# A change to a kernel

A Trainium2 kernel in Tile. Each change is traced through the code before it is run; then its result is given, and at the end why.

## The inputs

From the reference program:

~~~python
D_MODEL = 1024
BATCH = 1
SEQ = 2048
DEPTH = 1
CTX_LEN = 256
GRID_W = 64
N_MIXERS = 4
BRANCH_W = D_MODEL // 2
MIX_W = N_MIXERS * BRANCH_W
HEAD_DIM = 64
N_HEADS_A = BRANCH_W // HEAD_DIM
A_CONV = 4
RG_C = 8.0
B_CONV = 3
C_CONV = 31
POOL_WINDOWS = (2, 4, 8, 16)
POOL_GROUP = BRANCH_W // len(POOL_WINDOWS)
N_IN_SLOTS = 11
IN_W = N_IN_SLOTS * BRANCH_W
RMS_EPS = 1e-6
LN_EPS = 1e-5
kernel_name = "hybrid_parallel_group_flow_backbone"
_drawn_inputs = setup_inputs
def setup_inputs(seed: int = 0) -> dict:
    key = jax.random.key(seed)
    ks = jax.random.split(key, 26)
    f32 = jnp.float32
    nrm = lambda k, shape, s: jax.random.normal(k, shape, f32) * s
    u = jax.random.uniform(ks[12], (DEPTH, 2, BRANCH_W), f32, minval=0.9, maxval=0.999)
    pa = u ** (1.0 / RG_C)
    a_lam = jnp.log(pa) - jnp.log1p(-pa)
    return {
        "x": nrm(ks[0], (BATCH, SEQ, D_MODEL), 1.0),
        "c": nrm(ks[1], (BATCH, D_MODEL), 1.0),
        "ctx": nrm(ks[2], (BATCH, CTX_LEN, D_MODEL), 1.0),
        "c_ctx": nrm(ks[3], (D_MODEL,), 1.0),
        "mod_w": nrm(ks[4], (DEPTH, D_MODEL, 3 * D_MODEL), 0.5 * D_MODEL ** -0.5),
        "mod_b": nrm(ks[5], (DEPTH, 3 * D_MODEL), 0.02),
        "norm_g": 1.0 + nrm(ks[6], (DEPTH, D_MODEL), 0.05),
        "w_in": nrm(ks[7], (DEPTH, D_MODEL, IN_W), D_MODEL ** -0.5),
        "w_out": nrm(ks[8], (DEPTH, MIX_W, D_MODEL), MIX_W ** -0.5),
        "a_conv": nrm(ks[9], (DEPTH, 2, A_CONV, BRANCH_W), A_CONV ** -0.5),
        "a_wr": nrm(ks[10], (DEPTH, 2, N_HEADS_A, HEAD_DIM, HEAD_DIM), HEAD_DIM ** -0.5),
        "a_br": nrm(ks[11], (DEPTH, 2, BRANCH_W), 0.1),
        "a_wi": nrm(ks[13], (DEPTH, 2, N_HEADS_A, HEAD_DIM, HEAD_DIM), HEAD_DIM ** -0.5),
        "a_bi": nrm(ks[14], (DEPTH, 2, BRANCH_W), 0.1),
        "a_lam": a_lam,
        "b_conv": nrm(ks[15], (DEPTH, B_CONV, BRANCH_W), B_CONV ** -0.5),
        "c_conv": nrm(ks[16], (DEPTH, C_CONV, BRANCH_W), C_CONV ** -0.5),
        "c_ln_g": 1.0 + nrm(ks[17], (DEPTH, BRANCH_W), 0.05),
        "c_ln_b": nrm(ks[18], (DEPTH, BRANCH_W), 0.02),
        "c_pw": nrm(ks[19], (DEPTH, BRANCH_W, BRANCH_W), BRANCH_W ** -0.5),
        "c_pw_b": nrm(ks[20], (DEPTH, BRANCH_W), 0.02),
        "d_w": nrm(ks[21], (DEPTH, len(POOL_WINDOWS), POOL_GROUP, POOL_GROUP), POOL_GROUP ** -0.5),
        "d_b": nrm(ks[22], (DEPTH, len(POOL_WINDOWS), POOL_GROUP), 0.02),
        "d_scale": 1.0 + nrm(ks[23], (DEPTH, BRANCH_W), 0.1),
        "final_g": 1.0 + nrm(ks[24], (D_MODEL,), 0.05),
    }
def setup_inputs(seed=0):
    import zlib
    import numpy as np
    out = dict(_drawn_inputs(seed))
    spreads = {}
    factors = {'ctx': 200.0,
     'a_br': 8.0,
     'a_bi': 5.6,
     'c_ln_g': 22.802,
     'c_ln_b': 55.519,
     'c_pw_b': 41.663,
     'd_b': 8.0,
     'd_scale': 6.321,
     'c_ctx': 2.73}
    for name, (base, spread) in spreads.items():
        noise = np.random.default_rng([zlib.crc32(name.encode()), seed]).standard_normal(out[name].shape)
        drawn = base * np.exp(spread * noise) if base else spread * noise
        out[name] = __import__('jax').numpy.asarray(drawn.astype(out[name].dtype))
    for name, factor in factors.items():
        out[name] = (out[name] * factor).astype(out[name].dtype)
    return out
~~~

## The kernel

This version passes the check below. Parts that the changes do not touch are left out, as marked.

~~~python
from contextlib import ExitStack
import concourse.bass as bass
import concourse.tile as tile
from concourse import mybir
from concourse.masks import make_identity
from concourse._compat import with_exitstack
F32 = mybir.dt.float32
F32R = mybir.dt.float32r
AF = mybir.ActivationFunctionType
ALU = mybir.AluOpType
MUL, ADD, SUB = ALU.mult, ALU.add, ALU.subtract
P = 128
T = 2048
D = 1024
TC = 256
W = 512
NK = D // P
NQ = W // P
NB = T // 512
GW = 64
GR = T // GW
WINS = (2, 4, 8, 16)
RG_C = 8.0
RMS_EPS = 1e-6
LN_EPS = 1e-5
R_C, R_CK, R_MODB, R_NG, R_ACONV, R_BR, R_BI, R_LAM, R_BCONV, R_CCONV = 0, 2, 4, 10, 12, 20, 22, 24, 26, 29
R_LNG, R_LNB, R_PWB, R_DB, R_DSC, R_ALL = 60, 61, 62, 63, 64, 65
R_EARLY = 12
URGENT = 1000000
JOBS = (
# ... lines 31 to 33 left out
VA, ZA, BB, BC, BV, ZB, CA, CG, ZC, DV, ZD = range(11)
# ... lines 35 to 39 left out
):
    nc = tc.nc
    PSUM = bass.MemoryType.PSUM
    const = ctx.enter_context(tc.tile_pool(name="const", bufs=1))
    big = ctx.enter_context(tc.tile_pool(name="big", bufs=4))
    mid = ctx.enter_context(tc.tile_pool(name="mid", bufs=3))
    wst_p = ctx.enter_context(tc.tile_pool(name="wst", bufs=2))
    wp = ctx.enter_context(tc.tile_pool(name="wp", bufs=3))
    lru_p = ctx.enter_context(tc.tile_pool(name="lru", bufs=4))
    acc_p = ctx.enter_context(tc.tile_pool(name="acc", bufs=1))
    zp = ctx.enter_context(tc.tile_pool(name="zp", bufs=3))
    bp = ctx.enter_context(tc.tile_pool(name="bp", bufs=2))
    sm = ctx.enter_context(tc.tile_pool(name="sm", bufs=2))
    dram = ctx.enter_context(tc.tile_pool(name="dram", bufs=1, space=bass.MemoryType.DRAM))
    pm = ctx.enter_context(tc.tile_pool(name="pm", bufs=4, space=PSUM))
    pa = ctx.enter_context(tc.tile_pool(name="pa", bufs=2, space=PSUM))
    pg = ctx.enter_context(tc.tile_pool(name="pg", bufs=2, space=PSUM))
    def l4(name, dt=F32, shape=(P, 1024)):
        return lru_p.tile(list(shape), dt, tag="l4", name=name)
    def z2(name, shape=(P, 512)):
        return zp.tile(list(shape), F32, tag="z2", name=name)
    def b2(name):
        return bp.tile([P, 512], F32, tag="b2", name=name)
    def mid_t(name, shape, dt=F32):
        return mid.tile(list(shape), dt, tag="mid", name=name)
    def main_ps(name):
        return pm.tile([P, 512], F32, tag="pm", name=name)
    def aux_ps(name):
        return pa.tile([P, 512], F32, tag="pa", name=name)
    def gate_ps(name):
        return pg.tile([P, 512], F32, tag="pg", name=name)
    def follow(later, earlier, reason):
        dep = mybir.DependencyInfo(mybir.DependencyClass.NoSync, mybir.DependencyReason.DATA)
        tc.add_manual_dep(later.ins, earlier.ins.name, dep, reason=reason)
    def split(hi, lo, src, sub=None):
        nc.scalar.activation(hi, src, AF.Copy)
        (sub or nc.vector).tensor_tensor(lo, src, hi.bitcast(F32), op=SUB)
    rows1 = z2("rows1", shape=(R_EARLY, W))
    for eng, r, n, src in (
        (nc.scalar, R_C, 2, c.rearrange("b (h w) -> (b h) w", w=W)),
        (nc.scalar, R_CK, 2, c_ctx.rearrange("(h w) -> h w", w=W)),
        (nc.gpsimd, R_MODB, 6, mod_b.rearrange("l (h w) -> (l h) w", w=W)),
        (nc.gpsimd, R_NG, 2, norm_g.rearrange("l (h w) -> (l h) w", w=W)),
    ):
        with tc.high_priority(offset=3 * URGENT):
            eng.dma_start(rows1[r : r + n, :], src)
    modw_t = [big.tile([P, NK, D], F32, tag="big", name=f"modw{part}") for part in range(2)]
    def load_modw(kk):
        for part in (1, 0):
            e = part * D + 256 * kk
            nc.sync.dma_start(
                modw_t[part][:, :, 256 * kk : 256 * kk + 256],
                mod_w[0, :, e : e + 256].rearrange("(k p) e -> p k e", p=P),
            )
    xs = [[l4(f"xt{i}") for i in range(4)]]
    def load_x(b):
        for i in range(4):
            nc.sync.dma_start(xs[b][i], x[0, (4 * b + i) * P : (4 * b + i + 1) * P, :])
    with tc.high_priority(offset=2 * URGENT):
# ... lines 99 to 102 left out
    ident = const.tile([P, P], F32, name="ident")
    with tc.high_priority(offset=3 * URGENT):
        make_identity(nc, ident)
    onesm = const.tile([P, P], F32R, name="onesm")
    nc.scalar.activation(onesm, ident, AF.Copy, bias=1.0 / W, scale=0.0)
    fixed = const.tile([P, 4], F32, name="fixed")
# ... lines 109 to 111 left out
    pt = const.tile([P, NQ, R_ALL], F32, name="pt")
    def par(r, q):
        return pt[:, q, r : r + 1]
    def transpose_rows(rows, r0, n):
        ps = aux_ps("pps")
        for q in range(NQ):
            nc.tensor.transpose(ps[:, q * P : q * P + n], rows[:, q * P : (q + 1) * P], ident[:n, :n])
        nc.vector.tensor_copy(pt[:, :, r0 : r0 + n], ps.rearrange("p (q n) -> p q n", n=P)[:, :, :n])
    with tc.high_priority(offset=3 * URGENT):
        transpose_rows(rows1, 0, R_EARLY)
    sc = const.tile([P, NK, 2], F32, name="sc")
    schl = const.tile([P, NK, 4], F32R, name="schl")
    pick = const.tile([4, 2], F32, name="pick")
    nc.vector.tensor_tensor(pick, ident[:4, 0:2], ident[:4, 2:4], op=ADD)
    modw_hl = big.tile([P, 2, 2, NK, 256], F32R, tag="big", name="modwhl")
    gk = const.tile([P, NK], F32, name="gk")
    mb = const.tile([P, 24], F32, name="mb")
    with tc.high_priority(offset=3 * URGENT):
# ... lines 130 to 135 left out
    mod = const.tile([P, 3, NK, 2], F32, name="mod")
    smul = const.tile([P, NK, 2], F32, name="smul")
    def mod_products(which, w, acc):
        nc.vector.tensor_scalar(acc, w(0), sc[:, 0, which : which + 1], None, op0=MUL)
        for k in range(1, NK):
            nc.vector.scalar_tensor_tensor(acc, w(k), sc[:, k, which : which + 1], acc, op0=MUL, op1=ADD)
    def mod_sums(part, e0, n, which, acc):
        ps = aux_ps("modps")
        for e in range(n):
            nc.tensor.matmul(ps[:, 2 * e : 2 * e + 2], lhsT=acc[:, e * P : (e + 1) * P], rhs=ones2, start=True, stop=True)
        m = part * NK + e0
        nc.vector.tensor_tensor(mod[:, part, e0 : e0 + n, which], ps[:, : 2 * n : 2], mb[:, m : m + n], op=ADD)
    def mod_scale(s, which):
        return nc.vector.scalar_tensor_tensor(smul[:, s, which], mod[:, 1, s, which], 1.0, gk[:, s], op0=ADD, op1=MUL)
    mod_end = [None]
    def modulation_pair(kk):
        cols = slice(256 * kk, 256 * kk + 256)
        ps = aux_ps("modps")[:4, :]
# ... lines 154 to 175 left out
        for w in range(2):
            mod_end[0] = mod_scale(slice(2 * kk, 2 * kk + 2), w)
    def mod_tile(part, e, which, acc, ws):
        n = NK // len(ws)
        for i, t in enumerate(ws):
            r, col = i * n * P, part * D + e * P
            nc.sync.dma_start(t, mod_w[0, r : r + n * P, col : col + P].rearrange("(k p) e -> p k e", p=P))
        mod_products(which, lambda k: ws[k // n][:, k % n, :], acc)
    def prepare(xs, which, dst, junk, first=None):
        n = len(xs)
        ss = sm.tile([P, 2, 4], F32, tag="ss", name="ss")
        rs = sm.tile([P, 4], F32, tag="rs", name="rs")
# ... lines 188 to 194 left out
        ss = ss[:, 0, :], ss[:, 1, :]
        nc.vector.tensor_tensor(ss[0][:, :n], ss[0][:, :n], ss[1][:, :n], op=ADD)
        ss = ss[0]
# ... lines 198 to 226 left out
    def prepare_block(b, xs, first=None):
        t = big.tile([P, NK, 2, 512], F32R, tag="big", name=f"hb{b}")
        prepare(
            xs, 0, lambda kk: (t[:, 2 * kk : 2 * kk + 2, 0, :], t[:, 2 * kk : 2 * kk + 2, 1, :]),
            lambda i, u: t[:, 2 * i + u, u, :] if b > 0 else gate_ps("xsq"), first,
        )
        hb.append(t)
    def load_w(slot, q, spare=False, sub=None):
        col = slot * W + q * P
        res = []
        with tc.high_priority(offset=URGENT):
            for hf in range(2):
                ws = wst_p.tile([P, 4, P], F32, tag="wst", name="ws")
                r = hf * 512
                nc.sync.dma_start(ws, w_in[0, r : r + 512, col : col + P].rearrange("(k p) e -> p k e", p=P))
                if spare and hf == 1:
                    both = acc_p.tile([P, 2, 4, P], F32R, tag="acc", name="whl")
                    wh, wl = both[:, 0], both[:, 1]
                else:
                    wh = wp.tile([P, 4, P], F32R, tag="wh", name="wh")
                    wl = wp.tile([P, 4, P], F32R, tag="wl", name="wl")
                split(wh, wl, ws, sub)
                res.append((wh, wl))
        return res
    def passes(w, k):
        wh, wl = w[k // 4]
        return ((wh[:, k % 4, :], 0), (wh[:, k % 4, :], 1), (wl[:, k % 4, :], 0))
    def project(slot, q, evac):
        w = load_w(slot, q)
        for pr in range(2):
            ps = [main_ps(f"ps{slot}_{q}_{2 * pr + u}") for u in range(2)]
            for k in range(NK):
                for n, (wk, part) in enumerate(passes(w, k)):
                    for u in range(2):
                        nc.tensor.matmul(
                            ps[u], lhsT=wk, rhs=hb[2 * pr + u][:, k, part, :],
                            start=(k == 0 and n == 0), stop=(k == NK - 1 and n == 2),
                        )
            with tc.high_priority(offset=URGENT):
                for u in range(2):
                    evac(2 * pr + u, ps[u])
    def project_two(jobs, before=lambda b: None):
        ws = [load_w(slot, q, j == 1, nc.gpsimd if len(hb) == 1 else None) for j, (slot, q, _) in enumerate(jobs)]
        for b in range(NB):
            before(b)
            for j, (slot, q, evac) in enumerate(jobs):
                ps = main_ps(f"ps{slot}_{q}_{b}")
                for k in range(NK):
                    for n, (wk, part) in enumerate(passes(ws[j], k)):
                        nc.tensor.matmul(
                            ps, lhsT=wk, rhs=hb[b][:, k, part, :],
                            start=(k == 0 and n == 0), stop=(k == NK - 1 and n == 2),
                        )
                with tc.high_priority(offset=URGENT):
                    evac(b, ps)
    st = const.tile([P, NQ, 2], F32, name="st")
    lasts = const.tile([P, NQ, 2], F32, name="lasts")
    def gate_weights(q):
        gw = bp.tile([P, 4, P], F32, tag="b2", name="gw")
        nc.gpsimd.memset(gw, 0.0)
        for g, src in enumerate((a_wr, a_wi)):
            for hh in range(2):
                s = slice(hh * 64, hh * 64 + 64)
                nc.sync.dma_start(
                    gw[s, :, s].rearrange("p (n g) o -> p n g o", g=2)[:, :, g, :],
                    src[0, :, 2 * q + hh].rearrange("n i o -> i n o"),
                )
        return gw
    def split_gate_weights(q):
        gh = sm.tile([P, 4, P], F32R, tag="gwh", name="gwh", bufs=1)
        gl = sm.tile([P, 4, P], F32R, tag="gwl", name="gwl", bufs=1)
        split(gh, gl, gate_weights(q))
        return gh, gl
    last_act = [None]
    def lru_block(v, base, n, q, d, gw, init, tile4):
        w0 = R_ACONV + 4 * d
        o = base if d == 0 else base + 3
        xc = tile4("xc")
        nc.vector.tensor_scalar(xc, v[:, o : o + n], par(w0, q), None, op0=MUL)
        for k in range(1, 4):
            nc.vector.scalar_tensor_tensor(xc, v[:, o + k : o + k + n], par(w0 + k, q), xc, op0=MUL, op1=ADD)
        if n == TC:
            terms = ((gw, xc),)
        else:
            xh, xl = tile4("xh", F32R), tile4("xl", F32R)
            split(xh, xl, xc)
            terms = ((gw[0], xh), (gw[0], xl), (gw[1], xh))
        sig = []
        for g, bias in ((1, R_BI + d), (0, R_BR + d)):
            pss = []
            for u in range(0, n, 512):
                m = min(512, n - u)
                ps = gate_ps("gps")[:, :m]
                for i, (w, xx) in enumerate(terms):
                    nc.tensor.matmul(
                        ps, lhsT=w[:, 2 * d + g, :], rhs=xx[:, u : u + m], start=(i == 0), stop=(i == len(terms) - 1)
                    )
                pss.append((u, m, ps))
            dst = tile4("gate")
            for u, m, ps in pss:
                nc.scalar.activation(dst[:, u : u + m], ps, AF.Sigmoid, bias=par(bias, q))
            sig.append(dst)
        ig, r = sig
        a = tile4("a")
        nc.scalar.activation(a, r, AF.Exp, scale=nsp8[:, q, d : d + 1])
        nc.scalar.activation(r, r, AF.Tanh, scale=sp8[:, q, d : d + 1])
        nc.vector.tensor_tensor(ig, ig, xc, op=MUL)
        nc.scalar.activation(xc, a, AF.Square)
        nc.vector.scalar_tensor_tensor(xc, xc, 1.0, r, op0=ADD, op1=MUL)
        last_act[0] = nc.scalar.activation(xc, xc, AF.Sqrt)
        nc.vector.tensor_tensor(ig, ig, xc, op=MUL)
        if d == 0:
            nc.vector.tensor_tensor_scan(xc, a, ig, init, op0=MUL, op1=ADD)
        else:
            nc.vector.tensor_tensor_scan(xc[:, ::-1], a[:, ::-1], ig[:, ::-1], init, op0=MUL, op1=ADD)
        return xc
    def dram_t(name):
        return [dram.tile([P, 1024], F32, name=f"{name}_{pr}", tag=f"{name}_{pr}") for pr in range(2)]
    y_d = {(g, q): dram_t(f"y{g}{q}") for g in "abcd" for q in range(NQ)}
    dv_d = [dram_t(f"dv{q}") for q in range(NQ)]
    u_d = [dram_t(f"u{q}") for q in range(NQ)]
    PARTS = {
        (0, 0): ("a11", "s2", "s3", "s4"), (0, 1): ("a12", "s4"),
        (1, 0): ("s1", "s2", "s3", "s4"), (1, 1): ("a22", "s1", "s2", "s4"),
    }
    cat_d = {
        (name, h): dram.tile([P, 4, 8, P], F32, name=f"cat{name}{h}", tag=f"cat{name}{h}")
        for name in ("a11", "a12", "a22", "s1", "s2", "s3", "s4") for h in range(2)
    }
    begun = set()
    def to_cat(b, ch, y):
        second = ch < 4 or ch >= 12
        j = (ch if ch < 4 else ch - 8) if second else ch - 4
        for name in PARTS[b // 2, int(second)]:
            key = (name, b % 2, j)
            nc.gpsimd.dma_start(
                cat_d[name, b % 2][:, :, j, :], y.rearrange("p (i t) -> p i t", t=P),
                **({"accum_op": ADD} if key in begun else {}),
            )
            begun.add(key)
    def gated(g, q):
        ch = 4 * "abcd".index(g) + q
        def one(b, ps):
            sz = z2("sz")
            nc.scalar.activation(sz, ps, AF.Silu)
            if g == "c":
                nc.gpsimd.dma_start(y_d[g, q][b // 2][:, 512 * (b % 2) : 512 * (b % 2 + 1)], sz)
                return
            yt = z2("yt")
            nc.sync.dma_start(yt, y_d[g, q][b // 2][:, 512 * (b % 2) : 512 * (b % 2 + 1)])
            nc.vector.tensor_tensor(sz, sz, yt, op=MUL)
            to_cat(b, ch, sz)
        return one
    def c_slots(q):
        v = mid_t("vc", (P, T + 30))
        nc.gpsimd.memset(v[:, 0:15], 0.0)
        nc.gpsimd.memset(v[:, T + 15 : T + 30], 0.0)
        def ev_g(b, ps):
            nc.scalar.activation(v[:, 15 + 512 * b : 15 + 512 * (b + 1)], ps, AF.Sigmoid)
        def ev_a(b, ps):
            s = v[:, 15 + 512 * b : 15 + 512 * (b + 1)]
            nc.vector.tensor_tensor(s, ps, s, op=MUL)
        return v, ev_g, ev_a
    def c_conv31(v, q):
        for pr in range(2):
            o = 1024 * pr
            acc = acc_p.tile([P, 1024], F32, tag="acc", name="cacc")
            nc.vector.tensor_scalar(acc, v[:, o : o + 1024], par(R_CCONV, q), None, op0=MUL)
            for k in range(1, 31):
                nc.vector.scalar_tensor_tensor(acc, v[:, o + k : o + k + 1024], par(R_CCONV + k, q), acc, op0=MUL, op1=ADD)
            nc.gpsimd.dma_start(u_d[q][pr], acc)
    def group_c(q):
        v, ev_g, ev_a = c_slots(q)
        project(CG, q, ev_g)
        project(CA, q, ev_a)
        c_conv31(v, q)
    with tc.high_priority(offset=URGENT):
        prepare_block(0, xs[0], modulation_pair)
    def mid_pair():
        xm = [mid_t(f"xm{i}", (P, 2, D)) for i in range(2)]
        return [xm[i // 2][:, i % 2, :] for i in range(4)]
    xs.append(mid_pair())
    load_x(1)
    xs.append([l4(f"xt{i}") for i in range(4)])
    load_x(2)
    xs.append(mid_pair())
    load_x(3)
    def next_block(b):
        if b > 0:
            with tc.high_priority(offset=URGENT):
                prepare_block(b, xs[b])
    v0, ev_g, ev_a = c_slots(0)
    project_two([(CG, 0, ev_g), (CA, 0, ev_a)], next_block)
    rows2 = z2("rows2", shape=(R_ALL - R_EARLY, W))
    for r, n, src in (
        (R_ACONV, 8, a_conv.rearrange("l n k w -> (l n k) w")), (R_BR, 2, a_br.rearrange("l n w -> (l n) w")),
        (R_BI, 2, a_bi.rearrange("l n w -> (l n) w")), (R_LAM, 2, a_lam.rearrange("l n w -> (l n) w")),
# ... lines 424 to 426 left out
    ):
        nc.sync.dma_start(rows2[r - R_EARLY : r - R_EARLY + n, :], src)
    transpose_rows(rows2, R_EARLY, R_ALL - R_EARLY)
    lam = pt[:, :, R_LAM : R_LAM + 2]
    sp8 = const.tile([P, NQ, 2], F32, name="sp8")
    nsp8 = const.tile([P, NQ, 2], F32, name="nsp8")
    softplus = const.tile([P, 3, NQ, 2], F32, name="softplus")
    l1, l2, l3 = (softplus[:, i] for i in range(3))
    nc.scalar.activation(l1, lam, AF.Abs)
    nc.scalar.activation(l1, l1, AF.Exp, scale=-1.0)
    nc.vector.tensor_scalar(l2, l1, 2.0, None, op0=ADD)
    nc.vector.reciprocal(l2, l2)
    nc.vector.tensor_tensor(l1, l1, l2, op=MUL)
    nc.vector.tensor_tensor(l2, l1, l1, op=MUL)
    nc.vector.memset(l3, 1.0 / 19.0)
    for n in (17, 15, 13, 11, 9, 7, 5, 3, 1):
        nc.vector.tensor_tensor(l3, l3, l2, op=MUL)
        nc.vector.tensor_scalar(l3, l3, 1.0 / n, None, op0=ADD)
    nc.vector.tensor_tensor(l3, l3, l1, op=MUL)
    nc.vector.tensor_scalar(l2, lam, -1.0, 0.0, op0=MUL, op1=ALU.max)
    nc.vector.scalar_tensor_tensor(l3, l3, 2.0, l2, op0=MUL, op1=ADD)
    nc.vector.tensor_scalar(sp8, l3, RG_C, None, op0=MUL)
    nc.vector.tensor_scalar(nsp8, l3, -RG_C, None, op0=MUL)
    def context():
        def ctx_tiles():
            t = l4("lctx", shape=(P, 4, TC))
            it = iter(range(4))
            return lambda name: t[:, next(it), :]
        ct = [l4(f"ct{i}") for i in range(2)]
        for i in range(2):
            nc.sync.dma_start(ct[i], ctx_in[0, i * P : (i + 1) * P, :])
        hc = [mid_t(f"hc{i}", (P, 4, 2, TC), F32R) for i in range(2)]
        def dst(kk):
            t = hc[kk // 2][:, 2 * (kk % 2) : 2 * (kk % 2) + 2]
            return t[:, :, 0, :], t[:, :, 1, :]
        with tc.high_priority(offset=URGENT):
            prepare(ct, 1, dst, lambda i, u: gate_ps("xsq"))
        vx = []
        for q in range(NQ):
            w = load_w(VA, q)
            if q % 2 == 0:
                vx.append(l4("vctx", shape=(P, 2, 6 + TC)))
                nc.gpsimd.memset(vx[-1], 0.0)
            ps = aux_ps("psc")[:, :TC]
            for k in range(NK):
                for n, (wk, part) in enumerate(passes(w, k)):
                    nc.tensor.matmul(
                        ps, lhsT=wk, rhs=hc[k // 4][:, k % 4, part, :],
                        start=(k == 0 and n == 0), stop=(k == NK - 1 and n == 2),
                    )
            with tc.high_priority(offset=URGENT):
                nc.scalar.activation(vx[-1][:, q % 2, 3 : 3 + TC], ps, AF.Copy)
        for q in range(NQ):
            gw = gate_weights(q)
            for d in range(2):
                y = lru_block(vx[q // 2][:, q % 2, :], 0, TC, q, d, gw, 0.0, ctx_tiles())
                nc.vector.tensor_copy(st[:, q, d : d + 1], y[:, TC - 1 : TC] if d == 0 else y[:, 0:1])
    def group_a(q):
        v = mid_t("va", (P, T + 6))
        nc.gpsimd.memset(v[:, 0:3], 0.0)
        nc.gpsimd.memset(v[:, T + 3 : T + 6], 0.0)
        def evac(b, ps):
            nc.scalar.activation(v[:, 3 + 512 * b : 3 + 512 * (b + 1)], ps, AF.Copy)
# ... lines 490 to 511 left out
        def ev_c(b, ps):
            nc.scalar.activation(v[:, 1 + 512 * b : 1 + 512 * (b + 1)], ps, AF.Copy)
        def ev_v(b, ps):
            s = v[:, 1 + 512 * b : 1 + 512 * (b + 1)]
            nc.vector.tensor_tensor(s, ps, s, op=MUL)
        def ev_b(b, ps):
            o = 512 * b
            cv = z2("cvb")
            nc.vector.tensor_scalar(cv, v[:, o : o + 512], par(R_BCONV, q), None, op0=MUL)
            for k in (1, 2):
                nc.vector.scalar_tensor_tensor(cv, v[:, o + k : o + k + 512], par(R_BCONV + k, q), cv, op0=MUL, op1=ADD)
            nc.vector.tensor_tensor(cv, ps, cv, op=MUL)
            nc.gpsimd.dma_start(y_d["b", q][b // 2][:, 512 * (b % 2) : 512 * (b % 2 + 1)], cv)
# ... lines 525 to 527 left out
    def group_d(q):
# ... lines 529 to 531 left out
        def evac(b, ps):
            s = slice(512 * b, 512 * (b + 1))
            nc.scalar.activation(gf[:, s], ps, AF.Copy)
            if b % 2 == 1:
                s = slice(512 * (b - 1), 512 * (b + 1))
                nc.gpsimd.dma_start(dv_d[q][b // 2], gf[:, s])
        project(DV, q, evac)
        dw = sm.tile([P, P], F32, tag="dw", name="dw")
        nc.gpsimd.dma_start(dw, d_w[0, q])
        for rows, n in ((False, GW), (True, GR)):
            def along(t):
                return t.rearrange("p r c -> p c r") if rows else t
            t = along(g)
            if h > 1:
                pre = acc_p.tile([P, h - 1, GW] if rows else [P, GR, h - 1], F32, tag="acc", name="pre")
# ... lines 547 to 561 left out
        dbs = sm.tile([P, 1], F32, tag="dbs", name="dbs")
        nc.vector.tensor_tensor(dbs, par(R_DB, q), par(R_DSC, q), op=MUL)
        for b in range(NB):
            o, s = 512 * (b % 2), gf[:, 512 * b : 512 * (b + 1)]
            ic = b2("ic")
            nc.sync.dma_start(ic, inv_cnt[q : q + 1, 512 * b : 512 * (b + 1)].broadcast_to([P, 512]))
            nc.vector.tensor_tensor(s, s, ic, op=MUL)
            dv = b2("dvr")
            nc.sync.dma_start(dv, dv_d[q][b // 2][:, o : o + 512])
            nc.vector.tensor_tensor(s, s, dv, op=SUB)
            ps = gate_ps("dps")
            nc.tensor.matmul(ps, lhsT=dw, rhs=s, start=True, stop=True)
            nc.scalar.activation(s, ps, AF.Identity, bias=dbs, scale=par(R_DSC, q))
            nc.gpsimd.dma_start(y_d["d", q][b // 2][:, o : o + 512], s)
    pw = []
    def finish_c(b):
        if not pw:
            for i in range(NQ):
                ws = wst_p.tile([P, W], F32, tag="wst", name="pws")
                load = nc.scalar.dma_start(ws, c_pw[0, i * P : (i + 1) * P, :])
                follow(load, last_act[0], "the tiles of the recurrence are free after its last block")
                t = l4("pw", F32R, (P, 2, W))
                nc.scalar.activation(t[:, 0, :], ws, AF.Copy)
                nc.vector.tensor_tensor(t[:, 1, :], ws, t[:, 0, :].bitcast(F32), op=SUB)
                pw.append(t)
        if True:
            o = 512 * (b % 2)
            u = mid_t("uc", (P, NQ, 512))
            uf = u.rearrange("p q t -> p (q t)")
            for q in range(NQ):
                nc.sync.dma_start(u[:, q, :], u_d[q][b // 2][:, o : o + 512])
            def column_mean(name, src, t):
                nc.vector.tensor_tensor(t[:, :1024], src[:, :1024], src[:, 1024:], op=ADD)
                nc.vector.tensor_tensor(t[:, :512], t[:, :512], t[:, 512:1024], op=ADD)
                hl = acc_p.tile([P, 2, 512], F32R, tag="acc", name="hl")
                split(hl[:, 0, :], hl[:, 1, :], t[:, :512])
                ps = aux_ps(name)
                for i in range(2):
                    nc.tensor.matmul(ps, lhsT=onesm, rhs=hl[:, i, :], start=(i == 0), stop=(i == 1))
                return ps
            s = mid_t("us", (P, T))
            mu = column_mean("mups", uf, s)
            for q in range(NQ):
                nc.vector.tensor_tensor(u[:, q, :], u[:, q, :], mu, op=SUB)
            nc.scalar.activation(s, uf, AF.Square)
            var = column_mean("varps", s, s)
            rs = s[:, :512]
# ... lines 609 to 615 left out
            for q in range(NQ):
                split(hi[:, q, :], lo[:, q, :], u[:, q, :])
            for e in range(NQ):
                ps = aux_ps("pwps")
                es = slice(e * P, (e + 1) * P)
                for q in range(NQ):
                    for n, (w, a) in enumerate(((0, hi), (0, lo), (1, hi))):
                        nc.tensor.matmul(
                            ps, lhsT=pw[q][:, w, es], rhs=a[:, q, :], start=(q == 0 and n == 0), stop=(q == NQ - 1 and n == 2)
                        )
                y, zt = u[:, e, :], b2("zt")
                nc.sync.dma_start(zt, y_d["c", e][b // 2][:, o : o + 512])
                nc.scalar.activation(y, ps, AF.Identity, bias=par(R_PWB, e))
                nc.vector.tensor_tensor(y, y, zt, op=MUL)
                to_cat(b, 8 + e, y)
    def gate_mod(e):
        acc = sm.tile([P, P], F32, tag="macc", name="macc", bufs=1)
        mod_tile(2, e, 0, acc, [b2("mws").rearrange("p (k e) -> p k e", e=P) for _ in range(2)])
        mod_sums(2, e, 1, 0, acc)
    Z = {"a": ZA, "b": ZB, "c": ZC, "d": ZD}
    def z(g, q):
        project(Z[g], q, gated(g, q))
    run = {
        "A": group_a, "B": group_b, "C": group_c, "D": group_d, "F": finish_c, "G": gate_mod,
        "X": lambda _: context(), "Y": lambda _: c_conv31(v0, 0),
    }
    todo = JOBS.split()
    for job in todo:
        q = int(job[1])
        if job[0] in "abcd":
            z(job[0], q)
        else:
            run[job[0]](q)
    gps = aux_ps("gateT")
    gcol = sm.tile([P, NK], F32, tag="gcol", name="gcol", bufs=1)
    nc.vector.tensor_copy(gcol, mod[:, 2, :, 0])
    nc.tensor.transpose(gps[:NK, :P], gcol, ident)
    grow = sm.tile([NK, P], F32, tag="grow", name="grow", bufs=1)
    nc.vector.tensor_copy(grow, gps[:NK, :P])
    gd = dram.tile([NK, P], F32, name="gd", tag="gd")
    nc.sync.dma_start(gd, grow)
    project_two([(ZD, 3, gated("d", 3)), (ZA, 3, gated("a", 3))])
    def w_rows(second, k):
        ch = (k if k < 4 else 8 + k) if second else 4 + k
        return slice(ch * P, (ch + 1) * P)
    TERMS = {
        1: ("a11", ((0, 0),)),
        7: ("s3", ((1, 1), (0, 1))),
        2: ("a12", ((1, 0),)),
        6: ("s2", ((1, 1), (0, 1), (0, 0))),
        4: ("a22", ((1, 1), (0, 1), (0, 0), (1, 0))),
        5: ("s1", ((0, 1), (0, 0))),
        3: ("s4", ((1, 1),)),
    }
    SIGN = {7: (SUB,), 6: (SUB, ADD), 4: (SUB, ADD, SUB), 5: (SUB,)}
    hs = [slice(512 * u, 512 * (u + 1)) for u in range(2)]
    gate = acc_p.tile([P, D], F32, tag="acc", name="gaterow")
    nc.sync.dma_start(gate, gd.rearrange("k p -> (k p)").unsqueeze(0).broadcast_to([P, D]))
    def right(i):
        t = big.tile([P, NK, 2, 512], F32R, tag="big", name=f"wo{i}")
        for k in range(NK):
            blocks = []
            for n, (r, c) in enumerate(TERMS[i][1]):
                if n == 0:
                    ws = wst_p.tile([P, 512], F32, tag="wst", name="wos")
                elif n == 2:
                    ws = wp.tile([P, 512], F32, tag="wl", name="wot")
                else:
                    ws = wp.tile([P, 512], F32, tag="wh", name="wot")
                nc.sync.dma_start(ws, w_out[0, w_rows(r, k), hs[c]])
                blocks.append(ws)
            for op, ws in zip(SIGN.get(i, ()), blocks[1:]):
                nc.vector.tensor_tensor(blocks[0], blocks[0], ws, op=op)
            if i == 3:
                nc.vector.tensor_tensor(blocks[0], blocks[0], gate[:, hs[1]], op=MUL)
            split(t[:, k, 0, :], t[:, k, 1, :], blocks[0])
        return t
    ORDER = (1, 7, 2, 6, 4, 5, 3)
    ys = []
    with tc.high_priority(offset=URGENT):
        wo = right(ORDER[0])
    fg = l4("fg")
    nc.sync.dma_start(fg, final_g.unsqueeze(0).broadcast_to([P, D]))
    ys = [big.tile([P, 2, NK, 512], F32, tag="big", name=f"ys{u}") for u in range(2)]
    ya, yb, y11, y21 = (ys[u // 2][:, u % 2] for u in range(4))
    sst = const.tile([P, 2, 8, 2], F32, name="oss")
    ss = [[sst[:, r, p] for p in range(8)] for r in range(2)]
    def residual(y, r, p, u, gated_already=False):
        xt = z2("xo")
        nc.sync.dma_start(xt, x[0, (8 * r + p) * P : (8 * r + p + 1) * P, hs[u]])
        if not gated_already:
            nc.vector.tensor_tensor(y, y, gate[:, hs[u]], op=MUL)
        return nc.vector.tensor_tensor(y, y, xt, op=ADD)
    def squares(y, r, p, u):
        junk = b2("sq")
        nc.scalar.activation(junk, y, AF.Square, accum_out=ss[r][p][:, u : u + 1])
    def finish_row(r, p, y0, y1):
        rs = sm.tile([P, 1], F32, tag="ors", name="ors")
        s = ss[r][p]
        nc.vector.tensor_tensor(s[:, 0:1], s[:, 0:1], s[:, 1:2], op=ADD)
        nc.scalar.activation(rs, s[:, 0:1], AF.Sqrt, bias=eps_rms, scale=1.0 / D)
        nc.vector.reciprocal(rs, rs)
        for u, y in enumerate((y0, y1)):
            nc.vector.scalar_tensor_tensor(y, y, rs, fg[:, hs[u]], op0=MUL, op1=MUL)
            nc.sync.dma_start(out[0, (8 * r + p) * P : (8 * r + p + 1) * P, hs[u]], y)
    for n, i in enumerate(ORDER):
        name = TERMS[i][0]
        nxt = right(ORDER[n + 1]) if n + 1 < len(ORDER) else None
        for p in range(8):
            at = l4("at", shape=(P, 8, P))
            nc.sync.dma_start(at, cat_d[name, p // 4][:, p % 4])
            hl = mid_t("ahl", (P, 2, 8, P), F32R)
            with tc.high_priority(offset=URGENT):
                split(hl[:, 0], hl[:, 1], at)
            ps = main_ps(f"q{i}_{p}")
            for k in range(NK):
                for m, (a, w) in enumerate(((0, 0), (0, 1), (1, 0))):
                    nc.tensor.matmul(
                        ps, lhsT=hl[:, a, k, :], rhs=wo[:, k, w, :], start=(k == 0 and m == 0), stop=(k == NK - 1 and m == 2)
                    )
            va_, vb_, v11, v21 = ya[:, p], yb[:, p], y11[:, p], y21[:, p]
            with tc.high_priority(offset=URGENT):
                if i == 1:
                    nc.scalar.activation(va_, ps, AF.Copy)
                elif i == 7:
                    nc.vector.tensor_tensor(vb_, va_, ps, op=ADD)
                elif i == 2:
                    nc.vector.tensor_tensor(v11, va_, ps, op=ADD)
                elif i == 6:
                    nc.vector.tensor_tensor(va_, va_, ps, op=SUB)
                    nc.vector.tensor_tensor(vb_, vb_, ps, op=SUB)
                elif i == 4:
                    nc.vector.scalar_tensor_tensor(v21, vb_, -1.0, ps, op0=MUL, op1=SUB)
                elif i == 5:
                    nc.vector.tensor_tensor(vb_, ps, vb_, op=SUB)
                    nc.vector.tensor_tensor(va_, va_, ps, op=SUB)
                else:
                    nc.vector.tensor_tensor(va_, va_, ps, op=ADD)
            if i == 2:
                residual(v11, 0, p, 0)
                squares(v11, 0, p, 0)
            elif i == 4:
                residual(v21, 1, p, 0)
                squares(v21, 1, p, 0)
            elif i == 5:
                residual(vb_, 1, p, 1)
                squares(vb_, 1, p, 1)
                finish_row(1, p, v21, vb_)
                residual(va_, 0, p, 1)
            elif i == 3:
                with tc.high_priority(offset=URGENT):
                    squares(va_, 0, p, 1)
                    finish_row(0, p, v11, va_)
        wo = nxt
_INS = ["x", "c", "ctx", "c_ctx", "mod_w", "mod_b", "norm_g", "w_in", "w_out", "a_conv", "a_wr", "a_br", "a_wi",
        "a_bi", "a_lam", "b_conv", "c_conv", "c_ln_g", "c_ln_b", "c_pw", "c_pw_b", "d_w", "d_b", "d_scale", "final_g"]
_OUTS = [((1, T, D), "float32")]
def _inverse_counts():
    import numpy as np
    r, cidx = np.arange(GR), np.arange(GW)
    res = np.zeros((len(WINS), T), np.float32)
    for i, w in enumerate(WINS):
        nr = np.clip(r + w // 2, 0, GR) - np.clip(r - w // 2, 0, GR)
        ncl = np.clip(cidx + w // 2, 0, GW) - np.clip(cidx - w // 2, 0, GW)
        res[i] = (1.0 / (nr[:, None] * ncl[None, :])).reshape(-1)
    return res
def kernel(**inputs):
    import numpy as _np
# ... lines 784 to 786 left out
    from concourse.bass_utils import run_bass_kernel_spmd as _run
    nc = _bacc.Bacc("TRN2", target_bir_lowering=False, num_devices=1)
    arrays, args = {}, []
    named = [(n, _np.ascontiguousarray(inputs[n])) for n in _INS] + [("inv_cnt", _inverse_counts())]
    for name, a in named:
        arrays[f"in_{name}_dram"] = a
        args.append(nc.dram_tensor(f"in_{name}_dram", a.shape, _mybir.dt.from_np(a.dtype), kind="ExternalInput").ap())
    for i, (shape, dtype) in enumerate(_OUTS):
        dt = _mybir.dt.from_np(_np.dtype(dtype))
        args.append(nc.dram_tensor(f"out_{i}_dram", shape, dt, kind="ExternalOutput").ap())
    with _tile.TileContext(nc, schedule_with_timeline_sim=True) as tc:
        flow_backbone_kernel(tc, *args)
    r = _run(nc, [arrays], core_ids=[0])
    got = tuple(r.results[0][f"out_{i}_dram"] for i in range(len(_OUTS)))
    return got[0]
~~~

## The check

Each version is built for the chip and then run in the instruction-level simulator with its race detector on. The run must end, and the outputs must be finite and agree with the reference within bounds. A version can fail by a data race, a semaphore race, a deadlock, NaN or inf, wrong values, a read of memory that it has not written, or a refusal by the build. The simulator fills memory that was never written with NaN and refuses most reads of bytes that still belong to an earlier tile. Tile gives a tile its slot at its first write; tiles of one tag take their slots in the order in which the code first writes them, while other ready work may be reordered; a deadlock over slots is found when the kernel is built. The race detector takes semaphore waits and drains, with what follows from them, as order. Queue order serves between TensorE's matmuls and transposes, except in the row-tile case below; on another engine it does not order a compute instruction's write after an earlier compute instruction's read, whatever the distance. It also counts as data races, when nothing orders them, two engines on one PSUM bank and 32-partition quadrant, reads included; two matmuls from different row tiles of one tiling mode into one bank and quadrant; and two Pool instructions in which different Q7 cores both read or both write the same 16 partitions, the cores being counted from each operand's start partition. A wait on an engine's compute instruction covers its earlier compute instructions. Most reads of SBUF or PSUM bytes last written under another tensor's name are refused, padding included.

## Change 1, to the kernel above

~~~diff
--- before.py
+++ after.py
@@ -345,25 +345,11 @@
     y_d = {(g, q): dram_t(f"y{g}{q}") for g in "abcd" for q in range(NQ)}
     dv_d = [dram_t(f"dv{q}") for q in range(NQ)]
     u_d = [dram_t(f"u{q}") for q in range(NQ)]
-    PARTS = {
-        (0, 0): ("a11", "s2", "s3", "s4"), (0, 1): ("a12", "s4"),
-        (1, 0): ("s1", "s2", "s3", "s4"), (1, 1): ("a22", "s1", "s2", "s4"),
-    }
-    cat_d = {
-        (name, h): dram.tile([P, 4, 8, P], F32, name=f"cat{name}{h}", tag=f"cat{name}{h}")
-        for name in ("a11", "a12", "a22", "s1", "s2", "s3", "s4") for h in range(2)
-    }
-    begun = set()
+    first_d = [dram.tile([P, 4, 8, P], F32, name=f"first{b}", tag=f"first{b}") for b in range(NB)]
+    second_d = [dram.tile([P, 4, 8, P], F32, name=f"second{b}", tag=f"second{b}") for b in range(NB)]
     def to_cat(b, ch, y):
-        second = ch < 4 or ch >= 12
-        j = (ch if ch < 4 else ch - 8) if second else ch - 4
-        for name in PARTS[b // 2, int(second)]:
-            key = (name, b % 2, j)
-            nc.gpsimd.dma_start(
-                cat_d[name, b % 2][:, :, j, :], y.rearrange("p (i t) -> p i t", t=P),
-                **({"accum_op": ADD} if key in begun else {}),
-            )
-            begun.add(key)
+        dst = first_d[b][:, :, ch - 4] if 4 <= ch < 12 else second_d[b][:, :, ch if ch < 4 else ch - 8]
+        nc.gpsimd.dma_start(dst, y.rearrange("p (i t) -> p i t", t=P))
     def gated(g, q):
         ch = 4 * "abcd".index(g) + q
         def one(b, ps):
@@ -655,117 +641,150 @@
     gd = dram.tile([NK, P], F32, name="gd", tag="gd")
     nc.sync.dma_start(gd, grow)
     project_two([(ZD, 3, gated("d", 3)), (ZA, 3, gated("a", 3))])
-    def w_rows(second, k):
-        ch = (k if k < 4 else 8 + k) if second else 4 + k
-        return slice(ch * P, (ch + 1) * P)
-    TERMS = {
-        1: ("a11", ((0, 0),)),
-        7: ("s3", ((1, 1), (0, 1))),
-        2: ("a12", ((1, 0),)),
-        6: ("s2", ((1, 1), (0, 1), (0, 0))),
-        4: ("a22", ((1, 1), (0, 1), (0, 0), (1, 0))),
-        5: ("s1", ((0, 1), (0, 0))),
-        3: ("s4", ((1, 1),)),
-    }
-    SIGN = {7: (SUB,), 6: (SUB, ADD), 4: (SUB, ADD, SUB), 5: (SUB,)}
     hs = [slice(512 * u, 512 * (u + 1)) for u in range(2)]
     gate = acc_p.tile([P, D], F32, tag="acc", name="gaterow")
     nc.sync.dma_start(gate, gd.rearrange("k p -> (k p)").unsqueeze(0).broadcast_to([P, D]))
+    t_d = {i: dram.tile([P, NK, 512], F32, name=f"t{i}", tag=f"t{i}") for i in (1, 2)}
+    s_d = {i: dram.tile([P, 8, D], F32, name=f"s{i}", tag=f"s{i}") for i in (1, 2, 4)}
+    def w_block(r, c):
+        def rows(k):
+            ch = (k if k < 4 else 8 + k) if r else 4 + k
+            return w_out[0, ch * P : (ch + 1) * P, hs[c]]
+        return rows
+    def t_block(i):
+        return lambda k: t_d[i][:, k, :]
+    RIGHT = {
+        1: (w_block(0, 0), ()),
+        2: (w_block(1, 0), ()),
+        6: (t_block(1), ((ADD, w_block(1, 1), 2),)),
+        7: (w_block(1, 1), ((SUB, w_block(0, 1), None),)),
+        4: (t_block(2), ((SUB, w_block(1, 0), None),)),
+        5: (t_block(1), ()),
+        3: (w_block(1, 1), ()),
+    }
     def right(i):
         t = big.tile([P, NK, 2, 512], F32R, tag="big", name=f"wo{i}")
+        src, steps = RIGHT[i]
+        def one(k):
+            ws = wst_p.tile([P, 512], F32, tag="wst", name="wos")
+            nc.sync.dma_start(ws, src(k))
+            for op, other, keep in steps:
+                wt = wp.tile([P, 512], F32, tag="wh", name="wot")
+                nc.sync.dma_start(wt, other(k))
+                nc.vector.tensor_tensor(ws, ws, wt, op=op)
+                if keep is not None:
+                    nc.gpsimd.dma_start(t_d[keep][:, k, :], ws)
+            split(t[:, k, 0, :], t[:, k, 1, :], ws)
+        return t, one
+    def first_t(k):
+        ws, wt = (wst_p.tile([P, 512], F32, tag="wst", name="wos"), wp.tile([P, 512], F32, tag="wl", name="wot"))
+        nc.sync.dma_start(ws, w_block(0, 0)(k))
+        nc.sync.dma_start(wt, w_block(0, 1)(k))
+        nc.vector.tensor_tensor(ws, ws, wt, op=SUB)
+        nc.gpsimd.dma_start(t_d[1][:, k, :], ws)
+    def left(name, p):
+        b, t = divmod(p, 2)
+        if name[0] == "s":
+            return s_d[int(name[1])][:, p, :]
+        src = (first_d if name[2] == "1" else second_d)[b]
+        return src[:, t + (2 if name[1] == "2" else 0)].rearrange("p k t -> p (k t)")
+    def load_left(name, p):
+        t = l4(name)
+        nc.sync.dma_start(t, left(name, p))
+        return t
+    def sum_left(names, p, keep=None):
+        x, y = (load_left(n, p) for n in names)
+        nc.vector.tensor_tensor(x, x, y, op=ADD)
+        if keep is not None:
+            nc.gpsimd.dma_start(s_d[keep][:, p, :], x)
+        return x
+    with tc.high_priority(offset=URGENT):
+        wo, one = right(1)
         for k in range(NK):
-            blocks = []
-            for n, (r, c) in enumerate(TERMS[i][1]):
-                if n == 0:
-                    ws = wst_p.tile([P, 512], F32, tag="wst", name="wos")
-                elif n == 2:
-                    ws = wp.tile([P, 512], F32, tag="wl", name="wot")
-                else:
-                    ws = wp.tile([P, 512], F32, tag="wh", name="wot")
-                nc.sync.dma_start(ws, w_out[0, w_rows(r, k), hs[c]])
-                blocks.append(ws)
-            for op, ws in zip(SIGN.get(i, ()), blocks[1:]):
-                nc.vector.tensor_tensor(blocks[0], blocks[0], ws, op=op)
-            if i == 3:
-                nc.vector.tensor_tensor(blocks[0], blocks[0], gate[:, hs[1]], op=MUL)
-            split(t[:, k, 0, :], t[:, k, 1, :], blocks[0])
-        return t
-    ORDER = (1, 7, 2, 6, 4, 5, 3)
-    ys = []
-    with tc.high_priority(offset=URGENT):
-        wo = right(ORDER[0])
+            one(k)
     fg = l4("fg")
     nc.sync.dma_start(fg, final_g.unsqueeze(0).broadcast_to([P, D]))
-    ys = [big.tile([P, 2, NK, 512], F32, tag="big", name=f"ys{u}") for u in range(2)]
-    ya, yb, y11, y21 = (ys[u // 2][:, u % 2] for u in range(4))
+    ys0 = big.tile([P, 2, 8, 512], F32, tag="big", name="ys0")
+    ya, y11 = ys0[:, 0], ys0[:, 1]
     sst = const.tile([P, 2, 8, 2], F32, name="oss")
-    ss = [[sst[:, r, p] for p in range(8)] for r in range(2)]
-    def residual(y, r, p, u, gated_already=False):
+    def rows_of(r, p):
+        i = 4 * (p // 2) + 2 * r + p % 2
+        return slice(i * P, (i + 1) * P)
+    def residual(y, r, p, u):
         xt = z2("xo")
-        nc.sync.dma_start(xt, x[0, (8 * r + p) * P : (8 * r + p + 1) * P, hs[u]])
-        if not gated_already:
-            nc.vector.tensor_tensor(y, y, gate[:, hs[u]], op=MUL)
-        return nc.vector.tensor_tensor(y, y, xt, op=ADD)
-    def squares(y, r, p, u):
+        nc.sync.dma_start(xt, x[0, rows_of(r, p), hs[u]])
+        nc.vector.tensor_tensor(y, y, gate[:, hs[u]], op=MUL)
+        nc.vector.tensor_tensor(y, y, xt, op=ADD)
         junk = b2("sq")
-        nc.scalar.activation(junk, y, AF.Square, accum_out=ss[r][p][:, u : u + 1])
+        nc.scalar.activation(junk, y, AF.Square, accum_out=sst[:, r, p, u : u + 1])
     def finish_row(r, p, y0, y1):
         rs = sm.tile([P, 1], F32, tag="ors", name="ors")
-        s = ss[r][p]
+        s = sst[:, r, p]
         nc.vector.tensor_tensor(s[:, 0:1], s[:, 0:1], s[:, 1:2], op=ADD)
         nc.scalar.activation(rs, s[:, 0:1], AF.Sqrt, bias=eps_rms, scale=1.0 / D)
         nc.vector.reciprocal(rs, rs)
         for u, y in enumerate((y0, y1)):
             nc.vector.scalar_tensor_tensor(y, y, rs, fg[:, hs[u]], op0=MUL, op1=MUL)
-            nc.sync.dma_start(out[0, (8 * r + p) * P : (8 * r + p + 1) * P, hs[u]], y)
+            nc.sync.dma_start(out[0, rows_of(r, p), hs[u]], y)
+    ORDER = (1, 2, 6, 7, 4, 5, 3)
+    LEFT = {1: "a11", 2: "a12", 4: "a22", 5: "s1", 3: "s4"}
+    TILES = (4, 5, 0, 1, 6, 7, 2, 3)
+    AHEAD = {1: {1: 0, 3: 1, 5: 2, 7: 3}, 2: {1: 4, 3: 5, 5: 6, 7: 7}, 4: {1: 0, 2: 1, 3: 2, 5: 3, 7: 4}, 5: {1: 5, 3: 6, 5: 7}}
     for n, i in enumerate(ORDER):
-        name = TERMS[i][0]
-        nxt = right(ORDER[n + 1]) if n + 1 < len(ORDER) else None
-        for p in range(8):
-            at = l4("at", shape=(P, 8, P))
-            nc.sync.dma_start(at, cat_d[name, p // 4][:, p % 4])
+        if i == 7:
+            ys1 = big.tile([P, 2, 8, 512], F32, tag="big", name="ys1")
+            yb, y21 = ys1[:, 0], ys1[:, 1]
+        nxt = None
+        for m, p in enumerate(TILES):
+            if n + 1 < len(ORDER):
+                if m == 0:
+                    nxt, one = right(ORDER[n + 1])
+                one(m)
+            if i == 1:
+                first_t(m)
+            if m in AHEAD.get(i, ()):
+                sum_left(*((("a21", "a22"), TILES[AHEAD[i][m]], 1) if i < 3 else (("s2", "a12"), TILES[AHEAD[i][m]], 4)))
+            if i == 6:
+                at = sum_left(("s1", "a11"), p, 2)
+            elif i == 7:
+                at = sum_left(("a11", "a21"), p)
+            else:
+                at = load_left(LEFT[i], p)
             hl = mid_t("ahl", (P, 2, 8, P), F32R)
             with tc.high_priority(offset=URGENT):
-                split(hl[:, 0], hl[:, 1], at)
+                split(hl[:, 0].rearrange("p k t -> p (k t)"), hl[:, 1].rearrange("p k t -> p (k t)"), at)
             ps = main_ps(f"q{i}_{p}")
             for k in range(NK):
-                for m, (a, w) in enumerate(((0, 0), (0, 1), (1, 0))):
+                for e, (a, w) in enumerate(((0, 0), (0, 1), (1, 0))):
                     nc.tensor.matmul(
-                        ps, lhsT=hl[:, a, k, :], rhs=wo[:, k, w, :], start=(k == 0 and m == 0), stop=(k == NK - 1 and m == 2)
+                        ps, lhsT=hl[:, a, k, :], rhs=wo[:, k, w, :], start=(k == 0 and e == 0), stop=(k == NK - 1 and e == 2)
                     )
-            va_, vb_, v11, v21 = ya[:, p], yb[:, p], y11[:, p], y21[:, p]
+            va_, vb_, v11, v21 = ya[:, p], None if n < 3 else yb[:, p], y11[:, p], None if n < 3 else y21[:, p]
             with tc.high_priority(offset=URGENT):
                 if i == 1:
                     nc.scalar.activation(va_, ps, AF.Copy)
-                elif i == 7:
-                    nc.vector.tensor_tensor(vb_, va_, ps, op=ADD)
                 elif i == 2:
                     nc.vector.tensor_tensor(v11, va_, ps, op=ADD)
                 elif i == 6:
                     nc.vector.tensor_tensor(va_, va_, ps, op=SUB)
-                    nc.vector.tensor_tensor(vb_, vb_, ps, op=SUB)
+                elif i == 7:
+                    nc.vector.tensor_tensor(vb_, va_, ps, op=ADD)
                 elif i == 4:
                     nc.vector.scalar_tensor_tensor(v21, vb_, -1.0, ps, op0=MUL, op1=SUB)
                 elif i == 5:
-                    nc.vector.tensor_tensor(vb_, ps, vb_, op=SUB)
-                    nc.vector.tensor_tensor(va_, va_, ps, op=SUB)
+                    nc.vector.scalar_tensor_tensor(vb_, vb_, -1.0, ps, op0=MUL, op1=SUB)
+                    nc.vector.tensor_tensor(va_, va_, ps, op=ADD)
                 else:
                     nc.vector.tensor_tensor(va_, va_, ps, op=ADD)
+                    residual(va_, 0, p, 1)
+                    finish_row(0, p, v11, va_)
             if i == 2:
                 residual(v11, 0, p, 0)
-                squares(v11, 0, p, 0)
             elif i == 4:
                 residual(v21, 1, p, 0)
-                squares(v21, 1, p, 0)
             elif i == 5:
                 residual(vb_, 1, p, 1)
-                squares(vb_, 1, p, 1)
                 finish_row(1, p, v21, vb_)
-                residual(va_, 0, p, 1)
-            elif i == 3:
-                with tc.high_priority(offset=URGENT):
-                    squares(va_, 0, p, 1)
-                    finish_row(0, p, v11, va_)
         wo = nxt
 _INS = ["x", "c", "ctx", "c_ctx", "mod_w", "mod_b", "norm_g", "w_in", "w_out", "a_conv", "a_wr", "a_br", "a_wi",
         "a_bi", "a_lam", "b_conv", "c_conv", "c_ln_g", "c_ln_b", "c_pw", "c_pw_b", "d_w", "d_b", "d_scale", "final_g"]
~~~

### Trace

1. Hunks in order.
 - `cat_d`, `PARTS` and `begun` go. Eight DRAM tiles, `first_d[b]` and `second_d[b]` of [128,4,8,128], replace them. `to_cat` becomes one plain Pool-queue DMA.
 - `TERMS`, `SIGN` and `w_rows` go. DRAM tiles `t_d` {1,2} and `s_d` {1,2,4} and the `RIGHT` table arrive.
 - `right` returns a tile and a per-k builder. It uses tags big, wst and wh; `first_t` uses wst and wl.
 - `left`, `load_left` and `sum_left` use tag l4.
 - `ys0` is made before the loop, `ys1` at i == 7. `rows_of` interleaves the row halves. `residual` includes the squares.
 - The loop has a new order, `TILES` and `AHEAD`, and flipped signs for i == 5. The gate multiply on the weights of product 3 is gone.

2. `to_cat`: does every channel land once? ch 4..11 goes to `first_d[b][:, :, ch - 4]`, j 0..7. ch 0..3 goes to second j 0..3, and ch 12..15 to j 4..7. The destination is [128,4,128], equal to `y.rearrange("p (i t) -> p i t", t=P)`, with contiguous 128-element runs. `w_block(0,.)` takes channel 4+k. `w_block(1,.)` takes k for k<4 and 8+k (12..15) above. The contraction indices match. No accumulating DMA remains, so no read-modify-write ordering is left to judge here.

3. Row mapping: `left` uses b, t = divmod(p, 2) and tile t, or t+2 for row half 2. `rows_of(r,p)` gives 4*(p//2)+2r+p%2. For p=5: b=2, t=1, so r=0 gives tile 9 and r=1 gives tile 11; `left` reads block 2, sub-tiles 1 and 3, tokens 9*128 and 11*128. For p=0: tiles 0 and 2. For p=7: tiles 13 and 15. Input residual and output use the same function, so all 16 tiles are covered once.

4. Algebra. s1=A21+A22, s2=s1+A11, s4=s2+A12, t1=B11-B12, t2=t1+B22.
 - P1=A11B11, P2=A12B21, P6=s2·t2, P7=(A11+A21)(B22-B12), P4=A22(t2-B21), P5=s1·t1, P3=s4·B22.
 - v11=P1+P2, which is C11.
 - va=P1-P6 and vb=va+P7. So -vb=A21B11+A22(B11-B12+B22). Subtracting P4 leaves A21B11+A22B21, which is C21.
 - At i == 5, -vb-P5 = A21B12+A22B22, which is C22. This matches `scalar_tensor_tensor(vb_, vb_, -1.0, ps, op0=MUL, op1=SUB)`, and vb is untouched at i == 4, where only v21 is written.
 - va+P5 = A11B12-(s1+A11)B22, and adding P3 gives A11B12+A12B22, which is C12.
 The signs close.

5. Gate: is it applied exactly once to va? `RIGHT[3]` is plain B22. The old early residual on va at i == 5 is gone, and `residual(va_, 0, p, 1)` at i == 3 multiplies by `gate[:, hs[1]]` and then adds x. v11, v21 and vb each pass through `residual` once, and none of them feeds a later product sum. Squares columns: (0,p,0) at i=2, (1,p,0) at i=4, (1,p,1) at i=5, (0,p,1) at i=3, each before its `finish_row`.

6. Who writes `s_d` before it is read? `AHEAD[1]` gives indices 0..3 and `AHEAD[2]` gives 4..7, all through `TILES`, so s1 is whole before i == 6 loads it. i == 6 keeps s2 for all eight p. `AHEAD[4]` has 0,1,2,3,4 and `AHEAD[5]` has 5,6,7, so s4 is whole before i == 3. `LEFT[5]` reads s1, which exists. The Pool-queue write and sync-queue read are different queues, and the Trainium skill's DMA page says queues give no completion order. These are `dram.tile` objects, so the write-read dependence on each is recorded and a semaphore wait emitted.

7. Who writes `t_d`? `first_t(m)` runs for m 0..7 at i == 1, so t1 is whole. `RIGHT[6]` is built during n=1 from t1, adds B22 and stores t2. `RIGHT[7]` is built in n=2 from weights. `RIGHT[4]` is built in n=3 from t2. `RIGHT[5]` is built in n=4 from t1 and `RIGHT[3]` in n=5. All eight k are built because `one(m)` runs before each of the eight tiles. The inner matmul loop uses e, so m is not overwritten there.

8. Big tag, 4 slots of 32 KiB: can it lock?
 - First writes run wo1, wo2, ys0, wo6, wo7, wo4, ys1, wo5, wo3.
 - wo1, wo2, ys0 and wo6 can coexist once the four hb tiles end with `project_two`.
 - wo7 takes wo1's slot after i=1. wo4 takes wo2's after i=2.
 - ys1 is first written by the n=3 evacuation, after wo4, and takes wo6's slot, whose last matmul belongs to n=2. Live then: ys0, wo7, wo4, ys1.
 - wo5 takes wo7's and wo3 takes wo4's.
 Calling `big.tile` for ys1 before `right(4)` reserves nothing. `ys0` of [128,2,8,512] F32 is 32 KiB, as before. No cycle.

9. l4 tag, 4 slots: fg holds one to the end, after pw is released. `sum_left` needs two; at an AHEAD trip x and y are followed by at, for three. At i == 6 the pair is x and y, with x serving as at. Three free slots always suffice, since x waits only for its own DMA and split. wst (2 slots) alternates between `one` and `first_t`, each user finishing without needing a third. wh (3) and wl (3) need one at a time. gate's acc slot follows `whl`, with no later acc tile.

10. Operand legality: `hl[:, 0].rearrange("p k t -> p (k t)")` is [128,1024], contiguous, and at is [128,1024]. k-major order matches `hl[:, a, k, :]` with `first_d` laid out [tile, j, token]. The sums are SBUF to SBUF, and each VectorE evacuation has one PSUM input. The accumulation group is still 24 matmuls in one 2 KiB bank with start and stop at the ends. `None if n < 3` guards yb and y21, whose first uses are at n=3.

11. Precision: is anything larger than before? The sums contain the same blocks as the old TERMS and PARTS, up to sign and row grouping, and hi/lo splitting with three passes is kept. Moving the gate after product 3 only reorders a multiply.

12. JOBS and parts of the group functions are left out, so full channel coverage by the jobs rests on unseen lines; the change does not alter which `to_cat` calls are made. The riskiest new access is the s2 round trip through DRAM into s4. It closes on `at = sum_left(("s1", "a11"), p, 2)` for every p before the first `AHEAD[4]` trip, with the tile dependence. No fault was found; the forecast is a pass.

Verdict before the run: it passes the check (chance of passing: 88 in 100).

### Result

The version passed the check.

## Why change 1 passed

A near version deadlocked:

~~~text
DeadlockException: Deadlock detected!
Tile xo_10246 (needed by I-10247, InstDMACopy from kernel.py::708) is waiting for a slot of tag 'z2' of pool 'zp' (bufs=3); all of that tag's slots are held by xo_10111, xo_10158, xo_10199.
Tile ys1_9745 (needed by I-10110, InstTensorScalarPtr from kernel.py::769) is waiting for a slot of tag 'big' of pool 'big' (bufs=4); all of that tag's slots are held by wo5_10075, ys0_8698, ys0_8699, ys1_9744.
Tile q5_4_10438 (needed by I-10439, InstMatmult from kernel.py::753) is waiting for a slot of tag 'pa' of pool 'pa' (bufs=2); all of that tag's slots are held by q4_4_10085, q4_5_10132.
[cut]
~~~

From that version to this one (the hunks that bear on the fault; 3 others are left out):

~~~diff
--- before.py
+++ after.py
@@ -699,13 +705,14 @@
     fg = l4("fg")
     nc.sync.dma_start(fg, final_g.unsqueeze(0).broadcast_to([P, D]))
-    ya, y11 = (big.tile([P, 2, 8, 512], F32, tag="big", name="ys0")[:, u] for u in range(2))
+    ys0 = big.tile([P, 2, 8, 512], F32, tag="big", name="ys0")
+    ya, y11 = ys0[:, 0], ys0[:, 1]
     sst = const.tile([P, 2, 8, 2], F32, name="oss")
     def rows_of(r, p):
         i = 4 * (p // 2) + 2 * r + p % 2
         return slice(i * P, (i + 1) * P)
-    def residual(y, src, r, p, u):
+    def residual(y, r, p, u):
         xt = z2("xo")
         nc.sync.dma_start(xt, x[0, rows_of(r, p), hs[u]])
-        nc.vector.tensor_tensor(y, src, gate[:, hs[u]], op=MUL)
+        nc.vector.tensor_tensor(y, y, gate[:, hs[u]], op=MUL)
         nc.vector.tensor_tensor(y, y, xt, op=ADD)
         junk = b2("sq")
@@ -723,8 +730,9 @@
     LEFT = {1: "a11", 2: "a12", 4: "a22", 5: "s1", 3: "s4"}
     TILES = (4, 5, 0, 1, 6, 7, 2, 3)
-    banks = {}
+    AHEAD = {1: {1: 0, 3: 1, 5: 2, 7: 3}, 2: {1: 4, 3: 5, 5: 6, 7: 7}, 4: {1: 0, 2: 1, 3: 2, 5: 3, 7: 4}, 5: {1: 5, 3: 6, 5: 7}}
     for n, i in enumerate(ORDER):
         if i == 7:
-            yb, y21 = (big.tile([P, 2, 8, 512], F32, tag="big", name="ys1")[:, u] for u in range(2))
+            ys1 = big.tile([P, 2, 8, 512], F32, tag="big", name="ys1")
+            yb, y21 = ys1[:, 0], ys1[:, 1]
         nxt = None
         for m, p in enumerate(TILES):
@@ -746,35 +754,36 @@
             with tc.high_priority(offset=URGENT):
                 split(hl[:, 0].rearrange("p k t -> p (k t)"), hl[:, 1].rearrange("p k t -> p (k t)"), at)
-            if i not in (2, 3):
-                banks[p] = (main_ps if p < 4 else aux_ps if p < 6 else gate_ps)(f"q{i}_{p}")
-            ps = banks[p]
+            ps = main_ps(f"q{i}_{p}")
             for k in range(NK):
                 for e, (a, w) in enumerate(((0, 0), (0, 1), (1, 0))):
                     nc.tensor.matmul(
-                        ps, lhsT=hl[:, a, k, :], rhs=wo[:, k, w, :],
-                        start=(i not in (2, 3) and k == 0 and e == 0), stop=(k == NK - 1 and e == 2),
+                        ps, lhsT=hl[:, a, k, :], rhs=wo[:, k, w, :], start=(k == 0 and e == 0), stop=(k == NK - 1 and e == 2)
                     )
-            va_, v11 = ya[:, p], y11[:, p]
+            va_, vb_, v11, v21 = ya[:, p], None if n < 3 else yb[:, p], y11[:, p], None if n < 3 else y21[:, p]
             with tc.high_priority(offset=URGENT):
                 if i == 1:
                     nc.scalar.activation(va_, ps, AF.Copy)
                 elif i == 2:
-                    residual(v11, ps, 0, p, 0)
+                    nc.vector.tensor_tensor(v11, va_, ps, op=ADD)
                 elif i == 6:
                     nc.vector.tensor_tensor(va_, va_, ps, op=SUB)
                 elif i == 7:
-                    nc.vector.tensor_tensor(yb[:, p], va_, ps, op=ADD)
-                elif i in (4, 5):
-                    y = y21[:, p] if i == 4 else yb[:, p]
-                    nc.vector.scalar_tensor_tensor(y, yb[:, p], -1.0, ps, op0=MUL, op1=SUB)
+                    nc.vector.tensor_tensor(vb_, va_, ps, op=ADD)
+                elif i == 4:
+                    nc.vector.scalar_tensor_tensor(v21, vb_, -1.0, ps, op0=MUL, op1=SUB)
+                elif i == 5:
+                    nc.vector.scalar_tensor_tensor(vb_, vb_, -1.0, ps, op0=MUL, op1=SUB)
+                    nc.vector.tensor_tensor(va_, va_, ps, op=ADD)
                 else:
                     nc.vector.tensor_tensor(va_, va_, ps, op=ADD)
-                    residual(va_, va_, 0, p, 1)
+                    residual(va_, 0, p, 1)
                     finish_row(0, p, v11, va_)
-            if i == 4:
-                residual(y21[:, p], y21[:, p], 1, p, 0)
+            if i == 2:
+                residual(v11, 0, p, 0)
+            elif i == 4:
+                residual(v21, 1, p, 0)
             elif i == 5:
-                residual(yb[:, p], yb[:, p], 1, p, 1)
-                finish_row(1, p, y21[:, p], yb[:, p])
+                residual(vb_, 1, p, 1)
+                finish_row(1, p, v21, vb_)
         wo = nxt
 _INS = ["x", "c", "ctx", "c_ctx", "mod_w", "mod_b", "norm_g", "w_in", "w_out", "a_conv", "a_wr", "a_br", "a_wi",
~~~

The likeliest break was slots of tag `big`, which has `bufs=4`. The order of first writes is wo1, wo2, ys0, wo6, wo7, wo4, ys1, wo5, wo3, and never more than four tiles are live. That holds because `ys1 = big.tile([P, 2, 8, 512], F32, tag="big", name="ys1")` is one tile whose halves are `yb` and `y21`. `ys0` likewise serves `ya` and `y11`.

The near version called `big.tile` inside `for u in range(2)`, making two tiles for each. Its message shows this: ys0_8698, ys0_8699, ys1_9744 and wo5_10075 hold all four slots, while ys1_9745, the `y21` tile, waits. wo5 is first written before that tile because `one(m)` precedes the evacuation of product 4.

The message also shows q5_4 waiting for a `pa` bank held by q4_4 and q4_5. Evacuating those banks writes `y21`. wo5 is freed only after all of product 5's matmuls, so the cycle likely closes there. The xo wait on `z2` looks like a consequence.

The deciding rule comes from the text of the check and the message: a slot is taken at the first write, in code order, and slots are finite. The build found the deadlock, so no program reached a chip.

The trace in hindsight. Step 8 decided it: it ran the `big` slots and found ys0, wo7, wo4, ys1 live together, with wo5 taking wo7's slot. That recounts correctly, 32 KiB per tile included. It did not remark that one tile with two halves is what makes it fit.

Step 9 is false in one phrase: "x waits only for its own DMA and split". In an `AHEAD` trip x is never split; it waits for two loads, the add and the store to `s_d`. Three free slots still suffice.

The algebra of step 4 and the `AHEAD` counts of step 6 recount correctly. The pass settles the values and ordering doubts under the checker. Step 9's release of pw rests on `finish_c`, partly left out, and step 12's channel coverage on the left-out `JOBS`.

To carry over. When a change adds long-lived tiles to a tag that also rotates weights, count each `tile()` call inside a comprehension as its own slot, and list the live tiles at every first write, including the next product's weights prefetched before the current evacuation.
